# Expert gathers and scatters on the GpSimd queue sized by each expert's row width

A Trainium2 kernel in raw Bass, reviewed for correctness before it was run.

## The reference

~~~python
import math
import jax
import jax.numpy as jnp
from jax import lax
import numpy as np
D_MODEL = 1024
BATCH = 1
SEQ = 512
DEPTH = 2
GROUP_WIDTH = D_MODEL // 4
HEAD_DIM = 64
N_HEADS_A = GROUP_WIDTH // HEAD_DIM
DIFF_DH = HEAD_DIM // 2
N_HEADS_B = GROUP_WIDTH // HEAD_DIM
CONV_CH = GROUP_WIDTH
CONV_GROUPS = 4
CONV_K = 31
N_HEADS_D = GROUP_WIDTH // HEAD_DIM
DILATED_CFG = ((128, 1), (512, 4), (2048, 16))
GRID_W = 64
NA_KH_MAX = 8
NA_KW = 16
ROPE_THETA = 10000.0
Q_BLOCK = 128
N_GROUPS = 4
EXPERTS_PER_GROUP = 8
N_EXPERTS = N_GROUPS * EXPERTS_PER_GROUP
TOP_K_INNER = 2
D_EXPERT = D_MODEL // 2
MOE_BLOCK = 256
EPS = 1e-6
NEG_INF = -1e30
W_A = 3 * N_HEADS_A * HEAD_DIM
W_B = 3 * N_HEADS_B * HEAD_DIM
W_C = 2 * CONV_CH
W_D = 3 * N_HEADS_D * HEAD_DIM
P_IN = W_A + W_B + W_C + W_D
kernel_name = "hybrid_parallel_mixer_hmoe_block"
F32 = jnp.float32
def rms_norm(x, g):
    xf = x.astype(F32)
    y = xf * lax.rsqrt(jnp.mean(xf * xf, axis=-1, keepdims=True) + EPS)
    return (y * g.astype(F32)).astype(x.dtype)
def rotary(x):
    s, d = x.shape[1], x.shape[-1]
    inv = ROPE_THETA ** (-jnp.arange(0, d, 2, dtype=F32) / d)
    ang = jnp.arange(s, dtype=F32)[:, None] * inv[None, :]
    shp = (1, s) + (1,) * (x.ndim - 3) + (d // 2,)
    cos, sin = jnp.cos(ang).reshape(shp), jnp.sin(ang).reshape(shp)
    xf = x.astype(F32)
    x1, x2 = xf[..., : d // 2], xf[..., d // 2:]
    return jnp.concatenate([x1 * cos - x2 * sin, x2 * cos + x1 * sin], axis=-1).astype(x.dtype)
def diff_attention(q, k, v, lam_params, subln_g, layer_idx):
    b, s, h = q.shape[:3]
    lam_init = 0.8 - 0.6 * math.exp(-0.3 * layer_idx)
    lp = lam_params.astype(F32)
    lam = jnp.exp(jnp.sum(lp[0] * lp[1])) - jnp.exp(jnp.sum(lp[2] * lp[3])) + lam_init
    q, k = rotary(q), rotary(k)
    scale = DIFF_DH ** -0.5
    nqb = s // Q_BLOCK
    qb = jnp.moveaxis(q.reshape(b, nqb, Q_BLOCK, h, 2, DIFF_DH), 1, 0)
    def block(qi):
        sc = jnp.einsum('bqhce,bkhce->bhcqk', qi, k).astype(F32) * scale
        p = jax.nn.softmax(sc, axis=-1)
        a = p[:, :, 0] - lam * p[:, :, 1]
        return jnp.einsum('bhqk,bkhe->bqhe', a.astype(v.dtype), v)
    o = jnp.moveaxis(lax.map(block, qb), 0, 1).reshape(b, s, h, 2 * DIFF_DH)
    o = rms_norm(o, subln_g) * (1.0 - lam_init)
    return o.reshape(b, s, h * 2 * DIFF_DH)
def neighborhood_attention(q, k, v, rpb):
    b, s, h, e = q.shape
    rows = s // GRID_W
    kh = min(NA_KH_MAX, rows)
    kw = NA_KW
    qg = q.reshape(b, rows, GRID_W, h, e)
    kg = k.reshape(b, rows, GRID_W, h, e)
    vg = v.reshape(b, rows, GRID_W, h, e)
    ri = jnp.arange(rows)
    ci = jnp.arange(GRID_W)
    row_start = jnp.clip(ri - kh // 2, 0, rows - kh)
    row_idx = row_start[:, None] + jnp.arange(kh)[None, :]
    col_start = jnp.clip(ci - kw // 2, 0, GRID_W - kw)
    col_ok = (ci[None, :] >= col_start[:, None]) & (ci[None, :] < col_start[:, None] + kw)
    kr = kg[:, row_idx]
    vr = vg[:, row_idx]
    dr = row_idx - ri[:, None] + NA_KH_MAX - 1
    dc = jnp.clip(ci[None, :] - ci[:, None], -(kw - 1), kw - 1) + kw - 1
    bias = rpb.astype(F32)[:, dr[:, None, :, None], dc[None, :, None, :]]
    sc = jnp.einsum('bijhe,biawhe->bhijaw', qg, kr).astype(F32) * (e ** -0.5) + bias[None]
    sc = jnp.where(col_ok[:, None, :], sc, NEG_INF)
    p = jax.nn.softmax(sc.reshape(b, h, rows, GRID_W, kh * GRID_W), axis=-1).reshape(sc.shape)
    o = jnp.einsum('bhijaw,biawhe->bijhe', p.astype(v.dtype), vr)
    return o.reshape(b, s, h * e)
def conformer_conv(u, w_dw, b_dw, g_n, b_n):
    a, g = jnp.split(u, 2, axis=-1)
    z = a * jax.nn.sigmoid(g)
    z = lax.conv_general_dilated(
        z, w_dw[:, None, :].astype(z.dtype), window_strides=(1,),
        padding=[(CONV_K // 2, CONV_K // 2)], dimension_numbers=('NWC', 'WIO', 'NWC'),
        feature_group_count=CONV_CH) + b_dw.astype(z.dtype)
    b, s, ch = z.shape
    zf = z.astype(F32).reshape(b, s, CONV_GROUPS, ch // CONV_GROUPS)
    mu = jnp.mean(zf, axis=-1, keepdims=True)
    var = jnp.mean(jnp.square(zf - mu), axis=-1, keepdims=True)
    zn = ((zf - mu) * lax.rsqrt(var + EPS)).reshape(b, s, ch) * g_n.astype(F32) + b_n.astype(F32)
    return jax.nn.silu(zn).astype(u.dtype)
def dilated_branch(q, k, v, dilation, n_side):
    b, s, h, e = q.shape
    L = s // dilation
    blk = n_side
    nb = -(-L // blk)
    Lp = nb * blk
    def split(t):
        return t.reshape(b, L, dilation, h, e).transpose(0, 2, 1, 3, 4).reshape(b * dilation, L, h, e)
    qs, ks, vs = split(q), split(k), split(v)
    qb = jnp.pad(qs, ((0, 0), (0, Lp - L), (0, 0), (0, 0))).reshape(-1, nb, blk, h, e)
    def band(t):
        tp = jnp.pad(t, ((0, 0), (blk, Lp - L + blk), (0, 0), (0, 0))).reshape(-1, nb + 2, blk, h, e)
        return jnp.concatenate([tp[:, :-2], tp[:, 1:-1], tp[:, 2:]], axis=2)
    kb, vb = band(ks), band(vs)
    qpos = jnp.arange(nb)[:, None] * blk + jnp.arange(blk)[None, :]
    kpos = jnp.arange(nb)[:, None] * blk - blk + jnp.arange(3 * blk)[None, :]
    rel = kpos[:, None, :] - qpos[:, :, None]
    ok = (jnp.abs(rel) <= n_side) & (kpos[:, None, :] >= 0) & (kpos[:, None, :] < L)
    sc = jnp.einsum('ncqhe,nckhe->nhcqk', qb, kb).astype(F32) * (e ** -0.5)
    sc = jnp.where(ok, sc, NEG_INF)
    m = jnp.max(sc, axis=-1, keepdims=True)
    pe = jnp.exp(sc - m)
    l = jnp.sum(pe, axis=-1, keepdims=True)
    o = jnp.einsum('nhcqk,nckhe->ncqhe', (pe / l).astype(v.dtype), vb)
    lse = (m + jnp.log(l))[..., 0]
    def merge(t):
        t = t.reshape((b, dilation, Lp) + t.shape[2:])[:, :, :L]
        t = jnp.swapaxes(t, 1, 2)
        return t.reshape((b, s) + t.shape[3:])
    o = merge(o.reshape(b * dilation, Lp, h, e))
    lse = merge(jnp.transpose(lse, (0, 2, 3, 1)).reshape(b * dilation, Lp, h))
    return o, lse
def dilated_attention(q, k, v):
    b, s, h, e = q.shape
    q, k = rotary(q), rotary(k)
    outs, lses = [], []
    for window, dil in DILATED_CFG:
        o, lse = dilated_branch(q, k, v, dil, window // (2 * dil))
        outs.append(o)
        lses.append(lse)
    wts = jax.nn.softmax(jnp.stack(lses, axis=0), axis=0)
    o = jnp.einsum('gbsh,gbshe->bshe', wts, jnp.stack(outs, axis=0).astype(F32))
    return o.astype(v.dtype).reshape(b, s, h * e)
def expert_dispatch(xt, eid, gates, w_gate, w_up, w_down):
    T, d = xt.shape
    A = T * TOP_K_INNER
    flat_e = eid.reshape(-1)
    flat_tok = jnp.repeat(jnp.arange(T), TOP_K_INNER, total_repeat_length=A)
    flat_g = gates.reshape(-1)
    order = jnp.argsort(flat_e)
    se, stok, sg = flat_e[order], flat_tok[order], flat_g[order]
    counts = jnp.bincount(flat_e, length=N_EXPERTS)
    seg_start = jnp.cumsum(counts) - counts
    padded = (counts + MOE_BLOCK - 1) // MOE_BLOCK * MOE_BLOCK
    pad_end = jnp.cumsum(padded)
    pad_start = pad_end - padded
    dest = pad_start[se] + jnp.arange(A) - seg_start[se]
    nblk = A // MOE_BLOCK + N_EXPERTS
    buf_tok = jnp.zeros((nblk * MOE_BLOCK,), jnp.int32).at[dest].set(stok.astype(jnp.int32))
    blk_e = jnp.minimum(jnp.searchsorted(pad_end, jnp.arange(nblk) * MOE_BLOCK, side='right'), N_EXPERTS - 1)
    xb = xt[buf_tok].reshape(nblk, MOE_BLOCK, d)
    def run(args):
        xe, e_i = args
        hdn = jax.nn.silu(xe @ w_gate[e_i]) * (xe @ w_up[e_i])
        return hdn @ w_down[e_i]
    yb = lax.map(run, (xb, blk_e)).reshape(nblk * MOE_BLOCK, d)
    contrib = yb[dest].astype(F32) * sg[:, None]
    return jnp.zeros((T, d), F32).at[stok].add(contrib).astype(xt.dtype)
def hier_moe(h, w_rg, w_re, w_gate, w_up, w_down):
    b, s, d = h.shape
    xt = h.reshape(-1, d)
    lg = (xt @ w_rg).astype(F32)
    pg = jax.nn.softmax(lg, axis=-1)
    grp = jnp.argmax(lg, axis=-1)
    p_grp = jnp.take_along_axis(pg, grp[:, None], axis=-1)
    le = jnp.einsum('td,gde->tge', xt, w_re).astype(F32)
    le = jnp.take_along_axis(le, grp[:, None, None], axis=1)[:, 0]
    top_v, top_i = lax.top_k(le, TOP_K_INNER)
    gates = p_grp * jax.nn.softmax(top_v, axis=-1)
    eid = grp[:, None] * EXPERTS_PER_GROUP + top_i
    return expert_dispatch(xt, eid, gates, w_gate, w_up, w_down).reshape(b, s, d)
def setup_inputs(seed: int = 0) -> dict:
    key = jax.random.key(seed)
    ks = jax.random.split(key, 24)
    L, D = DEPTH, D_MODEL
    nrm = lambda k, shp, sc: jax.random.normal(k, shp, F32) * sc
    return {
        "x": nrm(ks[0], (BATCH, SEQ, D), 1.0),
        "c": nrm(ks[1], (BATCH, D), 1.0),
        "w_ada": nrm(ks[2], (L, D, 6 * D), 0.5 * D ** -0.5),
        "b_ada": nrm(ks[3], (L, 6 * D), 0.01),
        "g_norm1": 1.0 + nrm(ks[4], (L, D), 0.05),
        "g_norm2": 1.0 + nrm(ks[5], (L, D), 0.05),
        "w_in": nrm(ks[6], (L, D, P_IN), D ** -0.5),
        "diff_lambda": nrm(ks[7], (L, 4, DIFF_DH), 0.1),
        "diff_subln": 1.0 + nrm(ks[8], (L, 2 * DIFF_DH), 0.05),
        "na_rpb": nrm(ks[9], (L, N_HEADS_B, 2 * NA_KH_MAX - 1, 2 * NA_KW - 1), 0.05),
        "conv_dw": nrm(ks[10], (L, CONV_K, CONV_CH), CONV_K ** -0.5),
        "conv_b": nrm(ks[11], (L, CONV_CH), 0.01),
        "conv_norm_g": 1.0 + nrm(ks[12], (L, CONV_CH), 0.05),
        "conv_norm_b": nrm(ks[13], (L, CONV_CH), 0.01),
        "w_out": nrm(ks[14], (L, D, D), D ** -0.5),
        "w_router_group": nrm(ks[15], (L, D, N_GROUPS), D ** -0.5),
        "w_router_expert": nrm(ks[16], (L, N_GROUPS, D, EXPERTS_PER_GROUP), D ** -0.5),
        "w_exp_gate": nrm(ks[17], (L, N_EXPERTS, D, D_EXPERT), D ** -0.5),
        "w_exp_up": nrm(ks[18], (L, N_EXPERTS, D, D_EXPERT), D ** -0.5),
        "w_exp_down": nrm(ks[19], (L, N_EXPERTS, D_EXPERT, D), D_EXPERT ** -0.5),
        "g_final": 1.0 + nrm(ks[20], (D,), 0.05),
    }
def reference(x, c, w_ada, b_ada, g_norm1, g_norm2, w_in, diff_lambda, diff_subln, na_rpb,
              conv_dw, conv_b, conv_norm_g, conv_norm_b, w_out, w_router_group, w_router_expert,
              w_exp_gate, w_exp_up, w_exp_down, g_final):
    b, s, d = x.shape
    ca = jax.nn.silu(c)
    for l in range(DEPTH):
        mod = ca @ w_ada[l] + b_ada[l]
        sh1, sc1, gt1, sh2, sc2, gt2 = [m[:, None, :] for m in jnp.split(mod, 6, axis=-1)]
        h = rms_norm(x, g_norm1[l]) * (1.0 + sc1) + sh1
        proj = h @ w_in[l]
        pa, pb, pc, pd = jnp.split(proj, [W_A, W_A + W_B, W_A + W_B + W_C], axis=-1)
        qa, ka, va = jnp.split(pa, 3, axis=-1)
        ya = diff_attention(qa.reshape(b, s, N_HEADS_A, 2, DIFF_DH),
                            ka.reshape(b, s, N_HEADS_A, 2, DIFF_DH),
                            va.reshape(b, s, N_HEADS_A, HEAD_DIM),
                            diff_lambda[l], diff_subln[l], l)
        qb_, kb_, vb_ = [t.reshape(b, s, N_HEADS_B, HEAD_DIM) for t in jnp.split(pb, 3, axis=-1)]
        yb = neighborhood_attention(qb_, kb_, vb_, na_rpb[l])
        yc = conformer_conv(pc, conv_dw[l], conv_b[l], conv_norm_g[l], conv_norm_b[l])
        qd, kd, vd = [t.reshape(b, s, N_HEADS_D, HEAD_DIM) for t in jnp.split(pd, 3, axis=-1)]
        yd = dilated_attention(qd, kd, vd)
        mix = jnp.concatenate([ya, yb, yc, yd], axis=-1) @ w_out[l]
        x = x + gt1 * mix
        h2 = rms_norm(x, g_norm2[l]) * (1.0 + sc2) + sh2
        x = x + gt2 * hier_moe(h2, w_router_group[l], w_router_expert[l],
                               w_exp_gate[l], w_exp_up[l], w_exp_down[l])
    return rms_norm(x, g_final)
_drawn_inputs = setup_inputs
def setup_inputs(seed=0):
    import zlib
    import numpy as np
    out = dict(_drawn_inputs(seed))
    spreads = {}
    factors = {'b_ada': 3.309,
     'g_norm1': 3.564,
     'diff_lambda': 6.464,
     'diff_subln': 4.313,
     'na_rpb': 8.0,
     'conv_b': 8.0,
     'conv_norm_g': 5.059,
     'conv_norm_b': 24.344}
    for name, (base, spread) in spreads.items():
        noise = np.random.default_rng([zlib.crc32(name.encode()), seed]).standard_normal(out[name].shape)
        drawn = base * np.exp(spread * noise) if base else spread * noise
        out[name] = jnp.asarray(drawn.astype(out[name].dtype))
    for name, factor in factors.items():
        out[name] = (out[name] * factor).astype(out[name].dtype)
    return out
~~~

## The kernel before

This version passed the check below.

Parts that the change does not touch are left out, as marked.

~~~python
from contextlib import ExitStack
import concourse.bass as bass
from concourse import mybir
ALU = mybir.AluOpType
ACT = mybir.ActivationFunctionType
AX_X = mybir.AxisListType.X
F32 = mybir.dt.float32
I32 = mybir.dt.int32
U32 = mybir.dt.uint32
P = 128
D, S, DEPTH = 1024, 512, 2
TT = S // P
KD = D // P
NMOD = 6
GW = D // 4
HD = 64
DIFF = HD // 2
NH = GW // HD
P_IN = 3 * GW * 3 + 2 * GW
TAPS = 31
HALO = TAPS // 2
GRID_W, GRID_H, NA_W = 64, S // 64, 16
RPB_H, RPB_W = 15, 31
NG, EPG = 4, 8
NE = NG * EPG
DE = D // 2
KE = DE // P
NLOG = NG + NE
EPS = 1e-6
NEG = -1e30
HALF = P // 2
CAP = P
NBLK = S // CAP
SLOTS = 6
UNITS_ADA = NMOD * D // 512
WIN_COLS = [(6 * GW, 512), (8 * GW, 512), (10 * GW, 256), (0, 512), (2 * GW, 256), (3 * GW, 512), (5 * GW, 256)]
NORM1_UNITS = 4
GROUPS = "DAB"
FIRST_F = {"A": 0, "B": 2, "C": 4, "D": 6}
NO_SLOT = 4096
SUBLN_INIT = [0.8 - 0.6 * 2.718281828459045 ** (-0.3 * i) for i in range(DEPTH)]
CONSTS = {"ident": 128, "before": 128, "groupmean": 128, "ones": 128, "iota": NE, "bit": NE, "first": NG,
# ... lines 43 to 47 left out
NCONST = _n
TILES = [(g, hp, t, h) for g in GROUPS for hp in range(2) for t in range(TT) for h in range(2)]
NTILE = len(TILES)
NOUT = NTILE // 2
NSTEP = NTILE + 7
NPROB = 4
NA0 = NOUT // 3
SUBLN_STEP = 4 * NA0 + 4
# ... lines 56 to 61 left out
ADA_LATER = [[(l, u) for u in range(NORM1_UNITS, UNITS_ADA)] + [(l + 1, u) for u in range(NORM1_UNITS) if l + 1 < DEPTH]
             for l in range(DEPTH)]
ADA_DONE = [NORM1_UNITS + sum(map(len, ADA_LATER[:l])) for l in range(DEPTH + 1)]
# ... lines 65 to 75 left out
ORDER = unit_order()
UNIT = {key: n for n, key in enumerate(ORDER)}
NMAP = NTILE + NTILE // 3
def view(t, offset, dims):
    return bass.AP(t.tensor if isinstance(t, bass.AP) else t, offset, dims)
def plan_banks():
    used, at = [0] * 8, {}
# ... lines 83 to 138 left out
def program(nc, a):
    bank_of = plan_banks()
    ctx = ExitStack()
    with ctx:
        def sb(name, shape, dt=F32):
            return ctx.enter_context(nc.sbuf_tensor(name, shape, dt))
        def sem(name):
            return ctx.enter_context(nc.semaphore(name))
        def dram(name, shape, dt=F32):
            return nc.dram_tensor(name, shape, dt, kind="Internal").ap()
        xn2_d = [dram(f"xn2_d{l}", (S, D)) for l in range(DEPTH)]
        yexp_d = [dram(f"yexp_d{l}", (2 * S, D)) for l in range(DEPTH)]
        list_d = [dram(f"list_d{l}", (P * P, 1), I32) for l in range(DEPTH)]
        ps = ctx.enter_context(nc.psum_tensor("ps", [P, 8, 512], F32))
# ... lines 153 to 160 left out
        v = {g: arena[:, 6144 + 1024 * i:7168 + 1024 * i].rearrange("p (t c) -> p t c", t=TT) for i, g in enumerate(GROUPS)}
        xg = [arena[:, D * j:D * j + D] for j in range(2)]
        xgT = [arena[:, 2048 + D * j:2048 + D * j + D].rearrange("p (k s) -> p k s", k=KD) for j in range(2)]
        yexp = [arena[:, 4096 + D * j:4096 + D * j + D] for j in range(2)]
        sil = [arena[:, 6144 + DE * j:6144 + DE * j + DE] for j in range(2)]
        hid = [arena[:, 7168 + DE * j:7168 + DE * j + DE] for j in range(2)]
# ... lines 167 to 177 left out
        C = {k: cst[:, C_AT[k]:C_AT[k] + w] for k, w in CONSTS.items()}
# ... lines 179 to 214 left out
        vals = sb("vals", [P, 2 * TT], I32)
        lst = masks[:, 0, 0:P].bitcast(I32)
        gidx = masks[:, 0, P:2 * P].bitcast(I32)
        empty = masks[:, 1, 0:P].bitcast(I32)
        gcolumn = sb("gcolumn", [P, 1], I32)
        scolumn = sb("scolumn", [P, 1], I32)
        slot_in = [sem(f"slot_in{s}") for s in range(SLOTS)]
        filled = [sem(f"bank_filled{b}") for b in range(8)]
        drained = [sem(f"bank_drained{b}") for b in range(8)]
        consts_in, x_in, ids_in = sem("consts_in"), sem("x_in"), sem("ids_in")
        params_in = sem("params_in")
# ... lines 226 to 254 left out
        gidx_ready = sem("gidx_ready")
        xg_in = [sem(f"xg_in{j}") for j in range(2)]
        yrow_out = [sem(f"yrow_out{j}") for j in range(2)]
        ycomb_in = [sem(f"ycomb_in{j}") for j in range(2)]
        over_ready = sem("over_ready")
# ... lines 260 to 269 left out
        N_PARAMS, N_TABLES = 6, 9
# ... lines 271 to 274 left out
        def fills(ins, key):
            ins.then_inc(filled[bank_of[key][0]], 1)
        def drains(ins, key):
            ins.then_inc(drained[bank_of[key][0]], 1)
        def await_filled(eng, key):
            eng.wait_ge(filled[bank_of[key][0]], bank_of[key][1] + 1)
        def await_drained(eng, key):
            eng.wait_ge(drained[bank_of[key][0]], bank_of[key][1] + 1)
        def await_free(eng, key):
            if bank_of[key][1]:
                eng.wait_ge(drained[bank_of[key][0]], bank_of[key][1])
        def slot(unit):
            return ring[:, unit % SLOTS, :, :]
        def await_unit(eng, unit):
            eng.wait_ge(slot_in[unit % SLOTS], 16 * (unit // SLOTS + 1))
        def last_use(unit):
# ... lines 291 to 295 left out
            return (l, "out", TT - 1, u) if kind == "wout" else None
        def wide_words(eng, l):
            eng.wait_ge(over_ready, l + 1)
            return [eng.value_load(wide[l][0:1, j:j + 1], min_val=0, max_val=2 ** HE - 1) for j in range(2)]
        def by_width(eng, words, it, j, body):
            with eng.If(((words[j] >> it) & 1) > 0):
                body(P)
            with eng.Else():
                body(HALF)
        def on_overflow(eng, l):
            eng.wait_ge(over_ready, l + 1)
# ... lines 307 to 309 left out
        NQK = len(GROUPS) * TT
        def prob_of(n):
            return prob[n % NPROB]
        def await_prob(eng, l, n):
# ... lines 314 to 316 left out
            elif n >= 0:
                await_filled(eng, (l, "qkT", GROUPS[n // TT], n % TT))
        def expert_bank(l, b):
            return bank_of[(l, "exp", b)][1]
        HE = NE // 2
        def route(dve, link, l):
# ... lines 323 to 327 left out
            W = 2 * (S + 2 * HALO)
# ... lines 329 to 386 left out
            dve.wait_ge(list_in, 16 * (l + 1))
            link(dve.tensor_scalar(gidx, lst, S, -S, ALU.is_ge, ALU.mult))
            dve.tensor_tensor(gidx, lst, gidx, ALU.add).then_inc(gidx_ready, 1)
        def experts_dve(dve, l):
            def at(b, e):
                return e + expert_bank(l, b)
            def expert_tokens(e, j):
                dve.wait_ge(filled[4], at(4, e) + 1)
                if not isinstance(e, int) or e >= 2:
                    dve.wait_ge(filled[1], at(1, e) - 1)
                for q in range(4):
                    k = 4 + q
                    last = dve.tensor_scalar(xgT[j][:, k, :], ps[:, 4, P * q:P * q + P], modc[:, 3, k:k + 1],
                                             modc[:, 2, k:k + 1], ALU.mult, ALU.add)
                last.then_inc(drained[4], 1)
            def expert_hidden(e, it, j):
                def body(w):
                    dve.wait_ge(filled[1], at(1, e) + 1)
                    dve.wait_ge(drained[0], at(0, e) + 1)
                    if not isinstance(e, int) or e >= 2:
                        dve.wait_ge(filled[2], at(2, e) - 1)
                    dve.tensor_tensor(hid[j][0:w, :], ps[P - w:P, 1, :], sil[j][0:w, :], ALU.mult).then_inc(drained[1], 1)
                by_width(dve, words, it, j, body)
            def expert_rows(e, it, j):
                def body(w):
                    dve.wait_ge(filled[6], at(6, e) + 1)
                    if not isinstance(it, int) or it >= 1 or l:
                        dve.wait_ge(yrow_out[j], 16 * it + 16 * l * HE)
                    dve.tensor_copy(yexp[j][0:w, 512:D], ps[P - w:P, 6, :]).then_inc(drained[6], 1)
                by_width(dve, words, it, j, body)
            words = wide_words(dve, l)
            expert_tokens(0, 0)
            expert_hidden(0, 0, 0)
# ... lines 420 to 436 left out
            with on_overflow(dve, l):
                with dve.Fori(0, NE * (NBLK - 1)) as n:
# ... lines 439 to 446 left out
                    dve.wait_ge(over_pe[l], 4 * n + 4)
                    dve.tensor_copy(yexp[0][:, 512:D], ps[:, 6, :]).then_inc(over_dve[l], 1)
        block = ctx.enter_context(nc.Block())
        @block.sync
        def _(sp):
            def load(unit, dst, src):
                old = unit - SLOTS
                if old >= 0:
# ... lines 455 to 457 left out
                    else:
                        _, lo, e3 = ORDER[old]
                        e, c = divmod(e3, 3)
                        b = (0, 1, 6)[c]
                        sp.wait_ge(filled[b], expert_bank(lo, b) + e + 1)
                sp.dma_start(dst, src).then_inc(slot_in[unit % SLOTS], 16)
            def load_ada(l, u):
                unit = UNIT["ada", l, u]
                load(unit, slot(unit), a["w_ada"][l].rearrange("(p k) n -> p k n", k=KD)[:, :, 512 * u:512 * u + 512])
            sp.dma_start(ca[:, :], a["c"].rearrange("b (p k) -> (b p) k", k=KD)).then_inc(consts_in, 16)
            sp.dma_start(cst[:, :], a["consts"]).then_inc(consts_in, 16)
            for u in range(NORM1_UNITS):
                load_ada(0, u)
            for l in range(DEPTH):
                for n, (c0, w) in enumerate(WIN_COLS):
                    unit = UNIT["win", l, n]
                    load(unit, slot(unit)[:, :, 0:w], a["w_in"][l].rearrange("(p k) n -> p k n", k=KD)[:, :, c0:c0 + w])
                for m, u in ADA_LATER[l]:
                    load_ada(m, u)
                for n in range(2):
                    unit = UNIT["wout", l, n]
                    load(unit, slot(unit), a["w_out"][l].rearrange("(k p) n -> p k n", p=P)[:, :, 512 * n:512 * n + 512])
                w3 = [a[name][l].rearrange("(i j) (p k) n -> i j p (k n)", j=2, p=P)
                      for name in ("w_exp_gate", "w_exp_up", "w_exp_down")]
                for j in range(2):
                    for c in range(3):
                        unit = UNIT["exp", l, 3 * j] + c
                        load(unit, slot(unit).rearrange("p k n -> p (k n)"), w3[c][0, j])
                with sp.Fori(1, HE) as it:
                    for j in range(2):
                        for c, b in enumerate((0, 1, 6)):
                            unit = UNIT["exp", l, 3 * j] + c
                            sp.wait_ge(filled[b], 2 * it + (expert_bank(l, b) + j - 1))
                            sp.dma_start(slot(unit).rearrange("p k n -> p (k n)"), w3[c][it, j])\
                                .then_inc(slot_in[unit % SLOTS], 16)
                with on_overflow(sp, l):
                    sp.wait_ge(filled[6], expert_bank(l, 6) + NE)
                    sp.wait_ge(filled[1], expert_bank(l, 1) + NE)
                    flat = [a[name][l].rearrange("e (p k) n -> e p (k n)", p=P) for name in ("w_exp_gate", "w_exp_up", "w_exp_down")]
                    with sp.Fori(0, NBLK - 1) as b, sp.Fori(0, NE) as e:
                        sp.wait_ge(over_xg[l], 16 * NE * b + 16 * e + 16)
                        for c in range(3):
                            sp.dma_start(ring[:, c, :, :].rearrange("p k n -> p (k n)"), flat[c][e]).then_inc(over_w[l], 16)
                    sp.wait_ge(over_pe[l], 4 * NE * (NBLK - 1))
        @block.gpsimd
        def _(pool):
            chain = [0]
            def link(ins):
                chain[0] += 1
                ins.then_inc(pool_chain, 1)
                pool.wait_ge(pool_chain, chain[0])
            last_token, last_row = pool.to_reg(S - 1), pool.to_reg(2 * S - 1)
            pool.dma_start(vals[:, :], a["token_ids"]).then_inc(ids_in, 16)
            pool.memset(z[:, :, 0:HALO], 0.0).then_inc(halo_ready, 1)
            pool.memset(z[:, :, HALO + S:], 0.0).then_inc(halo_ready, 1)
            link(pool.memset(empty, NO_SLOT))
            for l in range(DEPTH):
                pool.dma_start(list_d[l].rearrange("(p e) o -> p (e o)", p=P), empty).then_inc(list_init, 16)
            for l in range(DEPTH):
                if l:
                    pool.wait_ge(x_done, TT * l)
                for n in range(2):
                    row = (3 * n + 2) * D
                    pool.dma_start(gate[:, n, :], view(a["b_ada"], l * NMOD * D + row, [[0, P], [1, D]])).then_inc(params_in, 16)
                pool.dma_start(lamrow, view(a["diff_lambda"], l * 4 * DIFF, [[0, P], [1, 4 * DIFF]])).then_inc(params_in, 16)
                pool.dma_start(subg[:, :], view(a["diff_subln"], l * HD, [[0, P], [1, HD]])).then_inc(params_in, 16)
                for f in range(2):
                    pool.dma_start(convw[:, f, :], a["conv_dw"][l, P * f:P * f + P, :])\
                        .then_inc(params_in, 16)
                for n, name in enumerate(("conv_b", "conv_norm_g", "conv_norm_b")):
                    pool.dma_start(convp[:, n, :], view(a[name], l * GW, [[1, P], [P, 2]]), allow_slow_non_contiguous=True).then_inc(table_in, 16)
                pool.dma_start(wr[:, :, 0:NG], a["w_router_group"][l].rearrange("(p k) g -> p k g", k=KD)).then_inc(table_in, 16)
                for g in range(NG):
                    pool.dma_start(wr[:, :, NG + EPG * g:NG + EPG * g + EPG],
                                   a["w_router_expert"][l, g].rearrange("(p k) e -> p k e", k=KD)).then_inc(table_in, 16)
                pool.wait_ge(list_init, 16 * DEPTH)
                pool.dma_start(masks[:, :, :], a["dilation"][0:2 * P, :].rearrange("(t p) k -> p t k", p=P)).then_inc(table_in, 16)
                pool.wait_ge(params_in, 16 * N_PARAMS * (l + 1))
                pool.wait_ge(table_in, 16 * N_TABLES * (l + 1))
                await_drained(pool, (l, "conv_in", 3))
                await_filled(pool, (l, "v", "B", TT - 1))
                acc = yT[:, FIRST_F["C"] + 1, :]
                link(pool.tensor_scalar(acc, z[:, 1, 0:S], convw[:, 1, 0:1], convp[:, 0, 1:2], ALU.mult, ALU.add))
                for k in range(1, TAPS):
                    part = yT[:, FIRST_F["B"] + k % 2, :]
                    link(pool.tensor_scalar(part, z[:, 1, k:k + S], convw[:, 1, k:k + 1], None, ALU.mult))
                    ins = pool.tensor_tensor(acc, acc, part, ALU.add)
                    if k < TAPS - 1:
                        link(ins)
                ins.then_inc(conv_done[1], 1)
                rows_b = RPB_H - 1
                for hp in range(2):
                    last = (hp + 1) * NTILE // 3 - 1
                    await_drained(pool, (l, "score", last, hp))
                    for h in range(2):
                        for up in range(2):
                            n = rows_b * GRID_W
                            pool.dma_start(bias_t[hp][GRID_W * up:GRID_W * up + GRID_W, n * h:n * h + n],
                                           a["rpb"][l, 2 * hp + h, :, GRID_W * (1 - up):GRID_W * (1 - up) + n])\
                                .then_inc(bias_in, 16)
                    pool.wait_ge(bias_in, 128 * l + 64 * (hp + 1))
                    for h in range(2):
                        n = rows_b * GRID_W
                        tab = bias_t[hp][:, n * h:n * h + n].rearrange("p (r w) -> p r w", w=GRID_W)
                        cm = view(cst, C_AT["colmask"], [[NCONST, P], [0, rows_b], [1, GRID_W]])
                        link(pool.tensor_scalar(tab, tab, HD ** 0.5, None, ALU.mult))
                        pool.tensor_tensor(tab, tab, cm, ALU.add).then_inc(bias_ready, 1)
                for t in range(TT):
                    for n in range(2):
                        await_drained(pool, (l, "out", t, n))
                        xh = x[:, t, 512 * n:512 * n + 512]
                        pool.tensor_tensor(xh, xh, tmp[:, n, :], ALU.add).then_inc(mixed, 1)
                pool.wait_ge(ids_in, 16)
                pool.wait_ge(pos_ready, l + 1)
                for n in range(2 * TT):
                    pool.indirect_dma_start(list_d[l], bass.IndirectOffsetOnAxis(ap=pos[:, n:n + 1], axis=0),
                                            vals[:, n:n + 1], None).then_inc(listed, 16)
                pool.wait_ge(listed, 16 * 2 * TT * (l + 1))
                pool.dma_start(lst, list_d[l].rearrange("(p e) o -> p (e o)", p=P)).then_inc(list_in, 16)
                pool.wait_ge(xn_out, 16 * TT * (l + 1))
                await_filled(pool, (l, "xT2", TT - 1, 1))
                for j in range(2):
                    link(pool.memset(xg[j], 0.0))
                pool.wait_ge(gidx_ready, l + 1)
                def gather(e):
                    pool.indirect_dma_start(xg[e % 2], None, xn2_d[l], bass.IndirectOffsetOnAxis(ap=gidx[:, e:e + 1], axis=0),
                                            bounds_check=last_token, oob_is_err=False).then_inc(xg_in[e % 2], 16)
                for e in range(2):
                    gather(e)
                for e in range(NE):
                    if e + 2 < NE:
                        pool.wait_ge(filled[4], expert_bank(l, 4) + e + 1)
                        gather(e + 2)
                    pool.wait_ge(drained[5], expert_bank(l, 5) + e + 1)
                    pool.wait_ge(drained[6], expert_bank(l, 6) + e + 1)
                    pool.indirect_dma_start(yexp_d[l], bass.IndirectOffsetOnAxis(ap=lst[:, e:e + 1], axis=0),
                                            yexp[e % 2], None, bounds_check=last_row, oob_is_err=False)\
                        .then_inc(yrow_out[e % 2], 16)
                for j in range(2):
                    pool.wait_ge(yrow_out[j], 16 * HE * (l + 1))
                with on_overflow(pool, l):
                    with pool.Fori(0, NE * (NBLK - 1)) as n:
                        pool.tensor_copy(gcolumn[:, :], gidx[:, bass.ds(n + NE, 1)])
                        pool.drain()
                        pool.indirect_dma_start(xg[0], None, xn2_d[l], bass.IndirectOffsetOnAxis(ap=gcolumn[:, :], axis=0),
                                                bounds_check=last_token, oob_is_err=False).then_inc(over_xg[l], 16)
                        pool.wait_ge(over_act[l], 4 * n + 4)
                        pool.wait_ge(over_dve[l], 3 * n + 3)
                        pool.tensor_copy(scolumn[:, :], lst[:, bass.ds(n + NE, 1)])
                        pool.drain()
                        pool.indirect_dma_start(yexp_d[l], bass.IndirectOffsetOnAxis(ap=scolumn[:, :], axis=0),
                                                yexp[0], None, bounds_check=last_row, oob_is_err=False)\
                            .then_inc(over_out[l], 16)
                        pool.wait_ge(over_out[l], 16 * n + 16)
                yv = yexp_d[l].rearrange("(k t p) d -> t p k d", k=2, p=P)
                for t in range(TT):
                    if t >= 2:
                        pool.wait_ge(x_done, TT * l + t - 1)
                    pool.dma_start(ycomb[t % 2], yv[t]).then_inc(ycomb_in[t % 2], 16)
            pool.wait_ge(x_done, TT * DEPTH)
            pool.dma_start(gate[:, 0, :], view(a["g_final"], 0, [[0, P], [1, D]])).then_inc(gfin_in, 16)
            for t in range(TT):
                pool.wait_ge(fin_ready, t + 1)
                pool.dma_start(a["out"].rearrange("b (t p) d -> t p (b d)", p=P)[t], x[:, t, :]).then_inc(out_done, 16)
            pool.wait_ge(out_done, 16 * TT)
        @block.tensor
        def _(pe):
            ident = C["ident"]
            def product(out, lhs, rhs, n=KD):
                for k in range(n):
                    last = pe.matmul(out, lhs(k), rhs(k), start=(k == 0), stop=(k == n - 1))
                return last
            def transposed_x(l, which):
                for t in range(TT):
                    pe.wait_ge(xs_ready, TT * (2 * l + which - 1) + t + 1)
                    for half in range(2):
                        key = (l, f"xT{which}", t, half)
                        await_free(pe, key)
                        for q in range(4):
                            k = 4 * half + q
                            last = pe.transpose(bank4(key)[:, q, :], xs[:, t, k:D:KD], ident)
                        fills(last, key)
            def ada(l, u):
                key, unit = (l, "ada", u), UNIT["ada", l, u]
                await_unit(pe, unit)
                await_free(pe, key)
                for r in range(2):
                    for q in range(4):
                        k = 4 * r + q
                        last = pe.matmul(bank(key)[32 * q:32 * q + 32, :], ca_rep[:, k, :], slot(unit)[:, k, :],
                                         start=(r == 0), stop=(r == 1), tile_position=(0, 32 * q))
                fills(last, key)
            def mod(l, u, part):
                key = (l, "mod", u)
                await_drained(pe, (l, "ada", u))
                await_free(pe, key)
                if u // 2 % 3 == 2:
                    fills(pe.matmul(bank(key), C["ones"], tmp[:, part, :], start=True, stop=True), key)
                    return
                p0 = HALF * (u % 2)
                for k in range(KD):
                    last = pe.matmul(bank(key)[p0:p0 + HALF, k:k + 1], tmp[:, part, k:512:KD], C["ones"][:, 0:1],
                                     start=True, stop=True, tile_position=(0, p0))
                fills(last, key)
            pe.wait_ge(consts_in, 32)
            pe.wait_ge(ca_ready, 1)
            for u in range(NORM1_UNITS + 1):
                if u < NORM1_UNITS:
                    ada(0, u)
                if u:
                    mod(0, u - 1, (u - 1) % 2)
            for l in range(DEPTH):
                transposed_x(l, 1)
                await_drained(pe, (l, "xT1", TT - 1, 0))
                await_drained(pe, (l, "xT1", TT - 1, 1))
                unit = UNIT["win", l, 0]
                await_unit(pe, unit)
                for i in range(4):
                    key = (l, "conv_in", i)
                    await_free(pe, key)
                    c0 = GW * (1 - i % 2) + P * (i // 2)
                    fills(product(bank(key), lambda k: slot(unit)[:, k, c0:c0 + P], lambda k: hT[:, k, :]), key)
                def qk_turn(g, t):
                    key = (l, "qkT", g, t)
                    n = GROUPS.index(g) * TT + t
                    pe.wait_ge(rot_ready, NQK * l + n + 1)
                    await_free(pe, key)
                    for f in range(4):
                        last = pe.transpose(bank4(key)[:, f, :], prob_of(n)[:, P * f:P * f + P], ident)
                    fills(last, key)
                for gi_, g in enumerate(GROUPS):
                    unit = UNIT["win", l, 1 + 2 * gi_]
                    await_unit(pe, unit)
                    for t in range(TT):
                        key = (l, "qk", g, t)
                        await_free(pe, key)
                        fills(product(bank(key), lambda k: hT[:, k, P * t:P * t + P], lambda k: slot(unit)[:, k, :]), key)
                        if t >= 2:
                            qk_turn(g, t - 2)
                    unit += 1
                    await_unit(pe, unit)
                    for t in range(TT):
                        key = (l, "v", g, t)
                        await_free(pe, key)
                        fills(product(bank(key)[:, 0:GW], lambda k: hT[:, k, P * t:P * t + P], lambda k: slot(unit)[:, k, 0:GW]), key)
                        if t < 2:
                            qk_turn(g, t + 2)
                def scores(i):
                    g, hp, t, h = TILES[i]
                    if i % (NTILE // 3) == 0:
                        await_drained(pe, (l, "qkT", g, TT - 1))
                    for c in range(2 if g == "A" else 1):
                        key = (l, "score", i, c)
                        p0, n = HD * h + DIFF * c, DIFF if g == "A" else HD
                        await_free(pe, key)
                        fills(pe.matmul(bank(key), qkT[g][p0:p0 + n, hp, P * t:P * t + P], qkT[g][p0:p0 + n, 2 + hp, :],
                                        start=True, stop=True), key)
                def turn(i):
# ... lines 716 to 805 left out
                def at(b, e):
                    return e + expert_bank(l, b)
                def await_bank_free(b, e):
                    pe.wait_ge(drained[b], at(b, e))
                def turn_tokens(e, it, j):
                    pe.wait_ge(xg_in[j], 16 * it + 16 * (l * HE + 1))
                    for half in range(2):
                        b = 3 + half
                        await_bank_free(b, e)
                        for q in range(4):
                            k = 4 * half + q
                            last = pe.transpose(bank_e(b).rearrange("p (a s) -> p a s", a=4)[:, q, :], xg[j][:, k:D:KD], ident)
                        last.then_inc(filled[b], 1)
                def await_slot(it, unit):
                    pe.wait_ge(slot_in[unit % SLOTS], 16 * it + 16 * (unit // SLOTS + 1))
# ... lines 821 to 827 left out
                def gate_up(e, it, j):
                    unit = UNIT["exp", l, 3 * j]
                    def body(w):
                        pe.wait_ge(drained[3], at(3, e) + 1)
                        pe.wait_ge(drained[4], at(4, e) + 1)
                        for c in range(2):
                            await_slot(it, unit + c)
# ... lines 835 to 837 left out
                        for c in range(2):
                            ends[c].then_inc(filled[c], 1)
                    by_width(pe, words, it, j, body)
                def turn_hidden(e, j):
                    pe.wait_ge(drained[1], at(1, e) + 1)
                    await_bank_free(2, e)
                    for c in range(KE):
                        last = pe.transpose(ps[:, 2, P * c:P * c + P], hid[j][:, c:DE:KE], ident)
                    last.then_inc(filled[2], 1)
                def down(e, it, j):
                    unit = UNIT["exp", l, 3 * j] + 2
                    wdn = slot(unit).rearrange("p k n -> p (k n)").rearrange("p (c n) -> p c n", c=KE)
                    def body(w):
                        pe.wait_ge(drained[2], at(2, e) + 1)
                        await_slot(it, unit)
                        for n in range(2):
# ... lines 854 to 856 left out
                        for c in range(2):
                            ends[c].then_inc(filled[5 + c], 1)
                    by_width(pe, words, it, j, body)
                words = wide_words(pe, l)
                turn_tokens(0, 0, 0)
                gate_up(0, 0, 0)
# ... lines 863 to 877 left out
                with on_overflow(pe, l):
                    with pe.Fori(0, NE * (NBLK - 1)) as n:
                        pe.wait_ge(over_xg[l], 16 * n + 16)
                        for k in range(KD):
                            last = pe.transpose(ps[:, 3 + k // 4, P * (k % 4):P * (k % 4) + P], xg[0][:, k:D:KD], ident)
                        last.then_inc(over_pe[l], 1)
                        pe.wait_ge(over_act[l], 4 * n + 1)
# ... lines 885 to 899 left out
        def _(act):
# ... lines 901 to 931 left out
            for l in range(DEPTH):
# ... lines 933 to 1018 left out
                for t in range(TT):
                    act.wait_ge(xs_ready, TT * (2 * l + 1) + t + 1)
                    act.dma_start(xn2_d[l].rearrange("(t p) d -> t p d", p=P)[t], xs[:, t, :]).then_inc(xn_out, 16)
                modulate(l, 2)
                for n in range(2):
# ... lines 1024 to 1026 left out
                def at(b, e):
                    return e + expert_bank(l, b)
                def expert_tokens(e, j):
                    act.wait_ge(filled[3], at(3, e) + 1)
                    if not isinstance(e, int) or e >= 2:
                        act.wait_ge(filled[1], at(1, e) - 1)
                    for q in range(4):
                        last = act.activation(xgT[j][:, q, :], ps[:, 3, P * q:P * q + P], ACT.Identity,
                                              scale=modc[:, 3, q:q + 1], bias=modc[:, 2, q:q + 1])
                    last.then_inc(drained[3], 1)
                def expert_silu(e, j):
                    act.wait_ge(filled[0], at(0, e) + 1)
                    if not isinstance(e, int) or e >= 2:
                        act.wait_ge(drained[1], at(1, e) - 1)
                    act.activation(sil[j], ps[:, 0, :], ACT.Silu).then_inc(drained[0], 1)
                def expert_hidden(e, j):
                    act.wait_ge(filled[2], at(2, e) + 1)
                    if not isinstance(e, int) or e >= 2:
                        act.wait_ge(filled[6], at(6, e) - 1)
                    act.activation(hidT[j].rearrange("p c s -> p (c s)"), ps[:, 2, :], ACT.Copy).then_inc(drained[2], 1)
                def expert_rows(e, it, j):
                    def body(w):
                        act.wait_ge(filled[5], at(5, e) + 1)
                        if not isinstance(it, int) or it >= 1 or l:
                            act.wait_ge(yrow_out[j], 16 * it + 16 * l * HE)
                        act.activation(yexp[j][0:w, 0:512], ps[0:w, 5, :], ACT.Copy).then_inc(drained[5], 1)
                    by_width(act, words, it, j, body)
                words = wide_words(act, l)
                expert_tokens(0, 0)
                expert_silu(0, 0)
# ... lines 1057 to 1079 left out
                with on_overflow(act, l):
                    with act.Fori(0, NE * (NBLK - 1)) as n:
# ... lines 1082 to 1090 left out
                        act.wait_ge(over_pe[l], 4 * n + 4)
                        act.activation(yexp[0][:, 0:512], ps[:, 5, :], ACT.Copy).then_inc(over_act[l], 1)
            act.wait_ge(x_done, TT * DEPTH)
            for t in range(TT):
                root_mean_square(t, TT * 2 * DEPTH + t)
        @block.vector
        def _(dve):
# ... lines 1098 to 1121 left out
            def mod_out(l, u):
# ... lines 1123 to 1135 left out
                dve.sem_inc(mod_ready, 1)
                dve.sem_inc(drained[bank_of[key][0]], 1)
            dve.wait_ge(x_in, 16)
            dve.wait_ge(ada_in, 48)
            for l in range(DEPTH):
# ... lines 1141 to 1160 left out
                for gi_, g in enumerate(GROUPS):
                    for t in range(TT):
# ... lines 1163 to 1170 left out
                        if g == "B":
                            drains(dve.tensor_copy(dst[:, :], bank(key)), key)
                            dve.wait_ge(drained[bank_of[key][0]], bank_of[key][1] + 1)
                            dve.sem_inc(rot_ready, 1)
                            continue
# ... lines 1176 to 1314 left out
_INS = ["x", "c", "na_rpb", "w_ada", "b_ada", "g_norm1", "g_norm2", "w_in", "diff_lambda", "diff_subln", "conv_dw", "conv_b",
        "conv_norm_g", "conv_norm_b", "w_out", "w_router_group", "w_router_expert", "w_exp_gate", "w_exp_up",
        "w_exp_down", "g_final"]
def shape_constants():
# ... lines 1319 to 1324 left out
    out["iota"] = np.tile(np.arange(NE), (P, 1))
    out["bit"] = np.tile(2.0 ** (np.arange(NE) // 2), (P, 1))
    out["first"] = np.tile(np.arange(NG, 0, -1), (P, 1))
# ... lines 1328 to 1336 left out
    out["colmask"] = np.tile(np.where(ok, 0.0, NEG), (2, 1))
# ... lines 1338 to 1345 left out
def kernel(**inputs):
    import numpy as np
    import concourse.bacc as bacc
    from concourse.bass_utils import run_bass_kernel_spmd
    nc = bacc.Bacc("TRN2", target_bir_lowering=False, num_devices=1)
    arrays = {n: np.ascontiguousarray(inputs[n]) for n in _INS}
    arrays["conv_dw"] = np.ascontiguousarray(np.transpose(arrays["conv_dw"], (0, 2, 1)))
# ... lines 1353 to 1356 left out
    aps = {n: nc.dram_tensor(f"in_{n}", v.shape, mybir.dt.from_np(v.dtype), kind="ExternalInput").ap()
           for n, v in arrays.items()}
    aps["out"] = nc.dram_tensor("out_0", (1, S, D), F32, kind="ExternalOutput").ap()
# ... lines 1360 to 1363 left out
~~~

## The change

The tensor, vector and scalar engines already run each expert at 128 or 64 rows, chosen by a per-expert bit in `wide[l]`. This change brings the GpSimd queue into line. It loads the same two words and branches with `by_width`, so the indirect gather into `xg` and the indirect scatter from `yexp` move only the first `w` rows. An expert with few tokens then costs half the descriptors, since its upper index rows only hold the empty marker.

~~~diff
--- before.py
+++ after.py
@@ -578,22 +578,31 @@
                 await_filled(pool, (l, "xT2", TT - 1, 1))
                 for j in range(2):
                     link(pool.memset(xg[j], 0.0))
                 pool.wait_ge(gidx_ready, l + 1)
+                words = wide_words(pool, l)
                 def gather(e):
-                    pool.indirect_dma_start(xg[e % 2], None, xn2_d[l], bass.IndirectOffsetOnAxis(ap=gidx[:, e:e + 1], axis=0),
-                                            bounds_check=last_token, oob_is_err=False).then_inc(xg_in[e % 2], 16)
+                    def body(w):
+                        if e >= 2:
+                            pool.wait_ge(filled[4], expert_bank(l, 4) + e - 1)
+                        pool.indirect_dma_start(xg[e % 2][0:w, :], None, xn2_d[l],
+                                                bass.IndirectOffsetOnAxis(ap=gidx[0:w, e:e + 1], axis=0),
+                                                bounds_check=last_token, oob_is_err=False).then_inc(xg_in[e % 2], 16)
+                    by_width(pool, words, e // 2, e % 2, body)
+                def scatter(e):
+                    def body(w):
+                        pool.wait_ge(drained[5], expert_bank(l, 5) + e + 1)
+                        pool.wait_ge(drained[6], expert_bank(l, 6) + e + 1)
+                        pool.indirect_dma_start(yexp_d[l], bass.IndirectOffsetOnAxis(ap=lst[0:w, e:e + 1], axis=0),
+                                                yexp[e % 2][0:w, :], None, bounds_check=last_row, oob_is_err=False)\
+                            .then_inc(yrow_out[e % 2], 16)
+                    by_width(pool, words, e // 2, e % 2, body)
                 for e in range(2):
                     gather(e)
                 for e in range(NE):
                     if e + 2 < NE:
-                        pool.wait_ge(filled[4], expert_bank(l, 4) + e + 1)
                         gather(e + 2)
-                    pool.wait_ge(drained[5], expert_bank(l, 5) + e + 1)
-                    pool.wait_ge(drained[6], expert_bank(l, 6) + e + 1)
-                    pool.indirect_dma_start(yexp_d[l], bass.IndirectOffsetOnAxis(ap=lst[:, e:e + 1], axis=0),
-                                            yexp[e % 2], None, bounds_check=last_row, oob_is_err=False)\
-                        .then_inc(yrow_out[e % 2], 16)
+                    scatter(e)
                 for j in range(2):
                     pool.wait_ge(yrow_out[j], 16 * HE * (l + 1))
                 with on_overflow(pool, l):
                     with pool.Fori(0, NE * (NBLK - 1)) as n:
~~~

## The check

The check is the build for the chip, then a run in the instruction-level simulator with its race detector on. The run must end, and the outputs must be finite and agree with the reference within bounds. The ways it can end:

A. it passes
B. a data race: two accesses to the same memory (SBUF, PSUM or DRAM) that nothing orders, a PSUM bank conflict among them
C. a semaphore race: a wait that different increments can meet, or an increment or clear that is not ordered with a wait and can change what the wait sees
D. deadlock or hang: instructions wait on each other for ever, whether the build finds the cycle, the simulator stops, or the run times out
E. NaN or inf turns up in an output or on the way
F. wrong values: finite, but they differ from the reference by more than the check allows
G. a read of memory that was never written or still holds another tile's data, or an access out of bounds
H. the build refuses the kernel: no space, an operand or instruction that the hardware rules do not allow, or a check of the builder such as low-precision accumulation
I. the chip stops the program with an error

## The review, before the run

**Width decision.** `by_width(pool, words, e // 2, e % 2, body)` reads bit `e // 2` of word `e % 2`. This is the same (it, j) split the other engines use for expert e = 2·it + j, and it matches `out["bit"]`, which is 2^(e // 2). All four engines read the same bytes of `wide[l]`, so they cannot disagree on `w`.

**Load of `wide[l]`.** `wide_words` waits `over_ready >= l + 1` before its `value_load`. The vector, tensor and scalar engines wait for the same value before any expert work. Therefore the increment cannot depend on a gather, and the earlier wait on this queue closes no cycle. The buffer is indexed by layer, so a later write to the same bytes is unlikely, though its declaration is not shown.

**Gather, reuse of `xg`.** The old wait was `filled[4] >= base + e + 1` before `gather(e + 2)`. The new wait, inside the body for expert e, is `base + e - 1`. For expert 2 both give base + 1, so the value is unchanged. Experts 0 and 1 need no wait, because `link(pool.memset(xg[j], 0.0))` completes first. Both branches contain the wait.

**Rows 64 to 127 of `xg` in a narrow gather.** The tensor engine still transposes all 128 rows. Those rows hold either the memset zeros or an earlier wide expert's rows, so they are written and finite.
- The old full gather left the same bytes there. The empty marker 4096 becomes 3584 in `gidx`, is above `last_token` = 511 and is skipped.
- Ordering is transitive: memset, `pool_chain` wait, gather issue, `xg_in`, tensor wait. An earlier wide gather was awaited through the same semaphore.
- The stale columns were already harmless, since the old full gather left the same bytes there.

**Scatter.** `yexp[e % 2][0:w, :]` is exactly what `expert_rows` writes on both engines. `lst[0:w, e:e + 1]` lists rows 0 to w - 1, because `list_d` is read as "(p e) o -> p (e o)". The dropped rows carried index 4096, above `last_row` = 1023, so no destination row is lost. A wrong width bit would already have broken the old kernel, since the compute engines produce only `w` rows.

**Semaphore counts.** Exactly one branch runs, so each expert issues one gather and one scatter. The Trainium skill's "DMA: Bandwidth & Descriptors" page says a software-generated DMA posts all sixteen increments whatever its shape, so 64 rows still give 16.
- Per layer `xg_in[j]` and `yrow_out[j]` each rise by 16·16 = 256, matching `16 * it + 16 * (l * HE + 1)` and `16 * HE * (l + 1)`.
- Only one transfer per semaphore is in flight. Gather e + 2 follows the transposes of e. Scatter e + 2 follows `drained[5]` and `drained[6]`, whose producers waited `yrow_out[j]` for e.

**Queue order.** `gather(e + 2)` still precedes `scatter(e)`, and every wait value is the old one. No new cycle appears.

**Overflow and next layer.** The overflow path keeps its 128-row transfers and its own index columns. The final `yrow_out` waits still stand before the reads of `yexp_d`.

**Build.** Slices of 64 rows from partition 0 are ordinary operands, and `yexp[j][0:w, ...]` was already used. This queue already had conditionals, loops and indirect DMAs with the register bounds (`on_overflow`). New here are `Else` and 64 static branches per layer, each computing a shift and a mask. Few of those values need to be live together: the two words, two bounds and a condition or two.

**Least trusted place.** The many branches on the GpSimd queue deserve the least trust, for register use and for indirect DMAs in conditional blocks. Next comes the unseen operand slicing in `gate_up`, which the change leaves alone.

Numerics are unchanged, since the same rows carry the same values.

A 88%, B 3%, C 2%, D 2%, E 0.5%, F 1%, G 1%, H 2%, I 0.5%

Forecast: A.

## The result

The version passed the check.

## Which parts matter

Each of these was run through the same check:

- the change without its part at lines 589 to 595 (from `pool.wait_ge(filled[4], expert_bank(l, 4) + e + 1)`) of the kernel before: passed the check

## Why

The change names fewer rows in the transfers of experts marked narrow and keeps every handshake. The places where it could have failed are these.

**Reuse of `xg`.** The wait moved into the gather and was renumbered from the transposed expert to the gathered one.
- Before, expert 0's turn in the loop waited for `expert_bank(l, 4) + e + 1` = base + 1 ahead of `gather(2)`. Now `gather(2)` itself waits for `expert_bank(l, 4) + e - 1` = base + 1.
- The tensor engine raises `filled[4]` with the last transpose of `turn_tokens`, after all eight reads of `xg[j]`. The refill therefore comes after those reads.
- Keeping `+ e + 1` inside the helper would hang (not run). `gather(2)` has to come before the tensor engine's `turn_tokens` for expert 2. It would wait for base + 3, which only that turn supplies, and that turn waits on `xg_in[0]` from `gather(2)`.
- Writing `+ e - 2` would let the gather overwrite `xg[0]` before expert 0's transposes had been awaited (not run).

**Rows 64 to 127 of `xg`.** All 128 rows are still transposed. `link(pool.memset(xg[j], 0.0))` writes both buffers in each layer, and the link waits for completion. The old gather skipped the same rows: marker 4096 becomes 3584 in `gidx`, above `last_token` = 511. Without the memset, a narrow first gather would leave those rows to whatever the arena held (not run).

**Rows of `yexp`.** For a narrow expert, `expert_rows` writes only `yexp[j][0:w, ...]` on both engines. The scatter reads those same rows after `drained[5]` and `drained[6]`. The old full scatter skipped the rest by index, since 4096 is above `last_row` = 1023. A narrow bit on an expert with more than 64 tokens would already have been a fault before, because the compute engines filled only 64 rows.

**Counts.** Either branch issues one DMA with one increment of 16. Per layer there are 16 gathers and 16 scatters per parity, or 256 on each semaphore, which is what `16 * HE * (l + 1)` expects of `yrow_out` and the last wait of `turn_tokens` in the layer expects of `xg_in`. An increment in only one branch would, once an expert took the other, leave `xg_in` or `yrow_out` short of these counts (not run).

**The selecting bit.** `e // 2` and `e % 2` match `it` and `j` on the other engines. Swapping the two would index `words`, which has two entries, out of range from expert 4 on, so the Python build would stop. A wrong shift within range would pick another expert's width and could drop live rows (neither was run).

**The load of the words.** `wide_words(pool, l)` waits for `over_ready` at `l + 1`. The tensor, vector and scalar engines wait for the same value before their expert work, so it needs no gather.

**The run with a part left out.** Without the part at lines 589 to 595, the old wait stands again before `gather(e + 2)`, and the full-width scatter replaces the call of `scatter(e)`. The narrow gather remains. That run passed, so the narrow gather works with a full scatter. The wait then occurs twice with the same value, which does no harm. It also shows that the narrow scatter is not needed for a correct result, as the index argument predicts.

**Not settled.** No run shows a narrow scatter with a full gather. Nothing shows which experts took which width, or whether the overflow path ran. The routing code that writes `wide[l]` is left out, so its threshold rests on the earlier pass.

## On a chip

The Trainium skill's "DMA: Bandwidth & Descriptors" page says DMAs from the GpSimd queue post all sixteen increments whatever the shape, so the counts should hold on a chip for 64 rows. Nothing shown tests these indirect DMAs inside `If`/`Else` blocks on a chip, or measures whether the saved rows outweigh the cost of 64 branches per layer.

## The review in hindsight

The forecast was right. The deciding step was putting numbers into the moved wait: "For expert 2 both give base + 1, so the value is unchanged." With that, and with the finding that out-of-bounds rows were already skipped, the new transfers touch the same live rows in the same order as before.

The place it trusted least, the branches on the GpSimd queue, was a fair choice. The passes show that the build accepts them, with all 64 branches per layer and also with only the gathers' 32.

One step stayed open: "a later write to the same bytes is unlikely" for `wide[l]` is a guess, since the declaration is left out. A firmer argument was at hand. `words` is read once per layer before the gathers, and the tensor engine's expert work cannot start before `xg_in`. Only a write after `over_ready` that nothing orders behind that read could matter.

## What to carry to other kernels

When a wait moves into a helper whose argument is shifted, put the first trip's number into the old and the new expression and compare. When a transfer is narrowed by a runtime bit, check that every consumer of the full tile finds the remaining rows written, that both branches raise the same semaphore by the same amount, and that every engine reads the same bit for the same item. If the rows dropped were already skipped by a bounds check, the narrow and the full transfer move the same rows, and the run with the full scatter agrees with that here. The waits and the counts still have to be checked.
